# A change to a kernel

A Trainium2 kernel in Tile. Each change is traced through the code before it is run; then its result is given, and at the end why.

## The inputs

From the reference program:

~~~python
D_MODEL = 1024
BATCH = 1
SEQ = 512
DEPTH = 2
DEC_BATCH = 8
DEC_SEQ = 4
PAST_LEN = 1024
PAGE_SIZE = 128
N_HEADS_RET = 4
HD_RET = 128
D_RET = N_HEADS_RET * HD_RET
N_HEADS_ATT = 8
HD_ATT = 64
D_ATT = N_HEADS_ATT * HD_ATT
D_MIX = D_RET + D_ATT
D_IN = 4 * D_RET + 3 * D_ATT
SPLITS = (D_RET, 2 * D_RET, 3 * D_RET, 4 * D_RET, 4 * D_RET + D_ATT, 4 * D_RET + 2 * D_ATT)
DIL_PATTERNS = ((128, 1), (512, 4), (2048, 16))
WIN_MAX = 2048
RET_CHUNK = 128
D_FF = 2816
CONV_W = 3
ROPE_THETA = 10000.0
EPS = 1e-6
kernel_name = "hybrid_retention_dilated_attn_convffn_step"
_drawn_inputs = setup_inputs
def setup_inputs(seed: int = 0) -> dict:
    key = jax.random.key(seed)
    ks = jax.random.split(key, 20)
    f32 = jnp.float32
    nrm = lambda k, shape, scale: scale * jax.random.normal(k, shape, f32)
    w_ctx = min(WIN_MAX, PAST_LEN)
    return {
        "x_prompt": nrm(ks[0], (BATCH, SEQ, D_MODEL), 1.0),
        "x_sample": nrm(ks[1], (DEC_BATCH, DEC_SEQ, D_MODEL), 1.0),
        "cache_win_k": nrm(ks[2], (DEPTH, DEC_BATCH, w_ctx, N_HEADS_ATT, HD_ATT), 1.0),
        "cache_win_v": nrm(ks[3], (DEPTH, DEC_BATCH, w_ctx, N_HEADS_ATT, HD_ATT), 1.0),
        "state_ret": nrm(ks[4], (DEPTH, DEC_BATCH, N_HEADS_RET, HD_RET, HD_RET), 0.5),
        "state_conv": nrm(ks[5], (DEPTH, DEC_BATCH, CONV_W - 1, 2 * D_FF), 0.5),
        "norm1_w": 1.0 + nrm(ks[6], (DEPTH, D_MODEL), 0.02),
        "w_in": nrm(ks[7], (DEPTH, D_MODEL, D_IN), D_MODEL ** -0.5),
        "ret_gn_w": 1.0 + nrm(ks[8], (DEPTH, D_RET), 0.02),
        "w_out": nrm(ks[9], (DEPTH, D_MIX, D_MODEL), D_MIX ** -0.5),
        "norm2_w": 1.0 + nrm(ks[10], (DEPTH, D_MODEL), 0.02),
        "w_up": nrm(ks[11], (DEPTH, D_MODEL, 2 * D_FF), D_MODEL ** -0.5),
        "conv_w": nrm(ks[12], (DEPTH, CONV_W, 2 * D_FF), CONV_W ** -0.5),
        "conv_b": nrm(ks[13], (DEPTH, 2 * D_FF), 0.02),
        "w_down": nrm(ks[14], (DEPTH, D_FF, D_MODEL), D_FF ** -0.5),
        "final_norm_w": 1.0 + nrm(ks[15], (D_MODEL,), 0.02),
    }
def setup_inputs(seed=0):
    import zlib
    import numpy as np
    out = dict(_drawn_inputs(seed))
    spreads = {}
    factors = {'ret_gn_w': 4.656, 'final_norm_w': 8.177, 'conv_b': 4.267}
    for name, (base, spread) in spreads.items():
        noise = np.random.default_rng([zlib.crc32(name.encode()), seed]).standard_normal(out[name].shape)
        drawn = base * np.exp(spread * noise) if base else spread * noise
        out[name] = __import__('jax').numpy.asarray(drawn.astype(out[name].dtype))
    for name, factor in factors.items():
        out[name] = (out[name] * factor).astype(out[name].dtype)
    return out
~~~

## The kernel

This version passes the check below. Parts that the changes do not touch are left out, as marked.

~~~python
from contextlib import ExitStack
import numpy as np
import concourse.bass as bass
import concourse.tile as tile
from concourse import mybir
from concourse._compat import with_exitstack
F32 = mybir.dt.float32
F32R = mybir.dt.float32r
AF = mybir.ActivationFunctionType
OP = mybir.AluOpType
PSUM = bass.MemoryType.PSUM
DEPTH, D, SEQ, NB, T = 2, 1024, 512, 8, 4
PAST = 1024
NT = SEQ + NB * T
HC = NT // 2
PC = SEQ // 2
SC = NB * T // 2
KB = D // 128
ZB = 28
FB = 22
GROUPS = ((0, 5), (5, 10), (10, 14), (14, 18), (18, 22))
EPS = 1e-6
NEG = -1e30
BLK = 562
NBLK = 51
DECAY = [float(np.exp(np.float32(128.0) * np.log1p(-np.exp2(np.float32(-5.0 - h))))) for h in range(4)]
DECAY_S = [float(np.exp(np.float32(4.0) * np.log1p(-np.exp2(np.float32(-5.0 - h))))) for h in range(4)]
CONST = {}
_at = 0
for _n, _w in (("ident", 128), ("pbias", 512), ("sbias", 640), ("nbias", 64), ("dmask", 512), ("qdec", 512),
               ("kdec", 4), ("dmask_s", 128), ("kdec_s", 4), ("qdec_s", 16), ("own", 8)):
    CONST[_n] = (_at, _w)
    _at += _w
NCONST = _at
P_CONV, P_NORM, P_GN = 0, 352, 392
NPAR = 400
SEM = {"pe": 0.22, "act": 0.2, "dve": 0.14, "pool": 0.08, "sp": 0.1}
def need(kind, *aps, banks=0):
    return kind, aps, banks
def free_size(ap):
    n = 1
    for d in ap.shape[1:]:
        n *= d
    return n
class Clock:
    def __init__(self):
        self.now = dict.fromkeys(SEM, 0.0)
        self.dma = 0.0
        self.wrote, self.used = {}, {}
    @staticmethod
    def key(ap):
        return ap.tensor.name
    def when(self, eng, aps):
        t = 0.0
        for ap in aps:
            e, end = self.wrote.get(self.key(ap), (eng, 0.0))
            t = max(t, end if e == eng else end + SEM[eng])
        return t
    def issue(self, eng, outs, ins, cost):
        t = max(self.now[eng], self.when(eng, ins))
        for o in outs:
            for e, end in (self.wrote.get(self.key(o), (eng, 0.0)), self.used.get(self.key(o), (eng, 0.0))):
                if e != eng:
                    t = max(t, end + SEM[eng])
        end = t + cost
        self.now[eng] = end
        for i in ins:
            self.used[self.key(i)] = (eng, end)
        for o in outs:
            self.wrote[self.key(o)] = (eng, end)
class Engine:
    def __init__(self, clock, kind, eng):
        self.clock, self.kind, self.eng = clock, kind, eng
    def __getattr__(self, method):
        f = getattr(self.eng, method)
        def call(*args, **kw):
            aps = [a for a in args if isinstance(a, bass.AP)]
            named = {k: a for k, a in kw.items() if isinstance(a, bass.AP)}
            outs, ins = aps[:1], aps[1:] + [a for k, a in named.items() if k != "accum_out"]
            if "accum_out" in named:
                outs.append(named["accum_out"])
            if method == "tensor_tensor_reduce":
                outs.append(ins.pop())
            self.charge(method, outs, ins, args, kw)
            return f(*args, **kw)
# ... lines 86 to 112 left out
PACE = 0.4
URGENT = ("evac", "norm", "tail", "ffn", "feed")
class Stream:
    def __init__(self, clock, share):
        self.clock = clock
        self.credit = 0.0
        self.share = share
        self.gens = []
        self.banks = 4
        self.block = 0
    def spawn(self, gen, name, first=None):
        g = [gen, name, first or need("if", lambda: True)]
        if name == "norm":
            self.gens.insert(0, g)
        else:
            self.gens.append(g)
    def _run(self, g):
        t = self.clock.now["pe"]
        try:
            g[2] = next(g[0])
        except StopIteration:
            self.gens.remove(g)
        self.credit -= self.clock.now["pe"] - t
    def _ready(self, g, now):
        kind, aps, banks = g[2]
        if kind == "if":
            return aps[0]()
        if banks > self.banks:
            return False
        if kind == "pe":
            return self.clock.when(kind, aps) <= now
        idle = g[1] in URGENT or self.clock.now[kind] <= now + 0.6
        return idle and self.clock.when(kind, aps) <= now + 0.25
    def one(self, gated):
# ... lines 147 to 157 left out
        return piece is not None
    def pump(self, cost=0.0):
        self.credit = min(self.credit + self.share * cost, 4.0)
        while self.one(True):
            pass
    def before(self, aps):
        while self.clock.when("pe", aps) > self.clock.now["pe"] and self.one(False):
            pass
    def until(self, cond):
        while not cond():
            if not self.one(False):
                wait = [g for g in self.gens if g[2][0] != "if" and g[2][2] <= self.banks]
                self._run(min(wait, key=lambda g: self.clock.when(g[2][0], g[2][1])))
    def drain(self, name):
        self.until(lambda: not any(g[1].startswith(name) for g in self.gens))
@with_exitstack
def trunk(ctx: ExitStack, tc: tile.TileContext, xin, w_in, w_out, w_up, w_down, kc, vc, s0, sctx_d, params_d,
# ... lines 175 to 177 left out
    pe, act, dve, pool, sp = (Engine(clock, k, e) for k, e in (
        ("pe", nc.tensor), ("act", nc.scalar), ("dve", nc.vector), ("pool", nc.gpsimd), ("sp", nc.sync)))
    cpool = ctx.enter_context(tc.tile_pool(name="consts", bufs=1))
    wpool = ctx.enter_context(tc.tile_pool(name="weights", bufs=1))
    work = ctx.enter_context(tc.tile_pool(name="work", bufs=1))
    psum = ctx.enter_context(tc.tile_pool(name="psum", bufs=1, space=PSUM))
    ctx.enter_context(tc.manual_schedule())
    st = Stream(clock, 0.8)
    uid = [0]
    def name(s):
        uid[0] += 1
        return f"{s}_{uid[0]}"
    def blk(shape, dt=F32, s="b"):
        return work.tile(shape, dt, name=name(s), tag="blk", bufs=NBLK)
    def PE(*aps, banks=0):
        return need("pe", *aps, banks=banks)
    def EW(eng, *aps):
        return need(eng, *aps)
    def IF(f):
        return need("if", f)
    def store(dst, src):
        def gen():
            sp.dma_start(dst, src)
            return
            yield
        st.spawn(gen(), "store", EW("sp", src))
    rot = {}
    def rotate(t, tag, bufs):
        ends = rot.setdefault(tag, [])
        if len(ends) >= bufs:
            old = clock.key(ends[len(ends) - bufs])
            last = max(clock.used.get(old, ("pe", 0.0)), clock.wrote.get(old, ("pe", 0.0)), key=lambda v: v[1])
            clock.used[clock.key(t)] = last
        ends.append(t)
        return t
    def sec(shape):
        st.banks -= 1
        return psum.tile(shape, F32, name=name("sec"), tag="sec", bufs=4)
    def done(n=1):
        st.banks += n
    def small(shape, s, bufs):
        return work.tile(shape, F32, name=name(s), tag=s, bufs=bufs)
    main = []
    halves = []
    def add_block(src, nk, rhs, evac, pre=None):
        i = len(main)
        parts = [(0, nk)] if nk <= 4 else [(0, (nk + 1) // 2), ((nk + 1) // 2, nk)]
        main.append(dict(src=src, nk=nk, rhs=rhs, evac=evac, pre=pre, first=len(halves), parts=parts))
        for a, b in parts:
            halves.append((i, a, b))
    raw, split = {}, {}
    def load_w(s):
        if s < len(halves):
            i, a, b = halves[s]
            raw[s] = rotate(wpool.tile([128, b - a, 128], F32, name=name("raw"), tag="raw", bufs=6), "raw", 6)
            sp.dma_start(raw[s], main[i]["src"][:, a:b, :])
    def split_w(s):
        if s < len(halves):
            i, a, b = halves[s]
            if i >= len(main) - KB:
                hi, lo = (blk([128, b - a, 128], F32R, n) for n in ("wh", "wl"))
            else:
                hi, lo = (rotate(wpool.tile([128, b - a, 128], F32R, name=name(n), tag=n, bufs=5), n, 5)
                          for n in ("wh", "wl"))
            w = raw.pop(s)
            act.activation(hi, w, AF.Copy)
            dve.tensor_sub(lo, w, hi.bitcast(F32))
            split[s] = (hi, lo)
    x = [cpool.tile([128, 2, HC], F32, name=f"x{n}") for n in range(KB)]
    par = cpool.tile([128, NPAR], F32, name="par")
    ones = cpool.tile([128, 128], F32, name="ones")
    eps = cpool.tile([128, 1], F32, name="eps")
    cst = cpool.tile([128, NCONST], F32, name="cst")
    C = {n: cst[:, a:a + w] for n, (a, w) in CONST.items()}
    ident = C["ident"]
    def load_consts():
        sp.dma_start(cst, consts_d)
    evacs = []
    def main_bank():
        st.until(lambda: len(evacs) < 2)
        return rotate(psum.tile([128, 2, 512], F32, name=name("ps"), tag="main", bufs=2), "main", 2)
    class Norm:
        def __init__(self, idx):
            self.idx = idx
            self.h, self.l = [], []
            self.acc = self.rstd = None
        def weight(self, n):
            return par[:, P_NORM + self.idx * 8 + n:P_NORM + self.idx * 8 + n + 1]
        def feed(self, n):
            if n == 0:
                act.preload_act_table_set("natural_log_exp_and_others")
            sq = blk([128, 2, HC], F32, "sq")
            if n == KB - 1:
                act.activation(sq, x[n], AF.Square)
            w = self.weight(n)
            h = blk([128, 2, HC], F32R, "xh")
            l = blk([128, 2, HC], F32R, "xl")
            act.activation(h, x[n], AF.Copy, scale=w)
            dve.scalar_tensor_tensor(l, x[n], w, h.bitcast(F32), op0=OP.mult, op1=OP.subtract)
            self.h.append(h)
            self.l.append(l)
            if n < KB - 1:
                act.activation(sq, x[n], AF.Square)
            self.add(n, sq)
        def later(self, n):
            def gen():
                self.feed(n)
                return
                yield
            st.spawn(gen(), "feed", EW("act", x[n]))
        def ready(self, n=KB):
            st.until(lambda: len(self.h) >= n)
        def add(self, n, sq):
            if n == 0:
                self.acc = sq
            else:
                (dve if n == KB - 1 else pool).tensor_add(self.acc, self.acc, sq)
        def rsqrt(self, c, ps, r, v, t):
            act.activation(r[:, c], ps[:, :HC], AF.Ln, bias=eps, scale=1.0 / D)
            act.activation(r[:, c], r[:, c], AF.Exp, scale=-0.5)
            dve.tensor_scalar(v[:, c], ps[:, :HC], -0.5 / D, -0.5 * EPS, op0=OP.mult, op1=OP.add)
            yield EW("dve", r)
            dve.tensor_mul(t[:, c], r[:, c], r[:, c])
            yield EW("dve", t)
            dve.tensor_mul(t[:, c], t[:, c], v[:, c])
            yield EW("dve", t)
            dve.scalar_tensor_tensor(r[:, c], t[:, c], 1.5, r[:, c], op0=OP.add, op1=OP.mult)
        def finish(self):
            yield IF(lambda: len(self.h) == KB)
            yield PE(self.acc, banks=2)
            ps = [sec([128, 512]) for c in range(2)]
            for c in range(2):
                pe.matmul(ps[c][:, :HC], lhsT=ones, rhs=self.acc[:, c, :], start=True, stop=True)
            self.acc = None
            r, v, t = (blk([128, 2, HC], F32, s) for s in ("rstd", "var", "tmp"))
            for c in range(2):
                yield EW("act", ps[c])
                yield from self.rsqrt(c, ps[c], r, v, t)
                done()
            self.rstd = r
    class Last(Norm):
        def part(self, n, c, ps):
            if n == 0:
                if c == 0:
                    act.preload_act_table_set("natural_log_exp_and_others")
                self.parts, self.out, self.sq = 0, [], {}
            if n % 2 == 0:
                self.out.append(blk([128, 2, HC], F32, "yo"))
            xc, o = x[n][:, c], self.out[-1]
            dve.tensor_add(xc, xc, ps)
            st.spawn(self.square(n, c, xc, o), "feed", EW("act", xc))
            if n == KB - 1:
                st.spawn(self.tail(c, self.out), "tail")
        def square(self, n, c, xc, o):
            sq = blk([128, HC], F32, "sq")
            act.activation(sq, xc, AF.Square)
            act.activation(o[:, n % 2], xc, AF.Copy, scale=self.weight(n))
            if n == 0:
                self.acc = sq
            elif n < KB - 2:
                (dve if c else pool).tensor_add(self.acc, self.acc, sq)
            else:
                self.sq[n] = sq
            self.parts += 1
            return
            yield
        def tail(self, c, out):
            yield IF(lambda: self.parts >= KB - 2)
            yield PE(self.acc, banks=1)
            p = sec([128, 512])
            pe.matmul(p[:, :HC], lhsT=ones, rhs=self.acc, start=True, stop=False)
            for n in (KB - 2, KB - 1):
                yield IF(lambda: n in self.sq)
                yield PE(self.sq[n])
                pe.matmul(p[:, :HC], lhsT=ones, rhs=self.sq[n], start=False, stop=n == KB - 1)
            yield EW("act", p)
            r, v, t = (blk([128, 1, HC], F32, s) for s in ("rstd", "var", "tmp"))
            yield from self.rsqrt(0, p, r, v, t)
            done()
            for m in (0, 2, 1, 3):
                yield EW("dve", r)
                (pool if m == 1 or c == 0 else dve).tensor_mul(out[m], out[m], r.to_broadcast([128, 2, HC]))
                sp.dma_start(y_o[c, :, 2 * m:2 * m + 2], out[m])
    norms = [[Norm(0), Norm(2)], [Norm(1), Norm(3)], [Last(4)]]
    def rhs_of(norm):
        def get(k):
            norm.ready(k + 1)
            return norm.h[k], norm.l[k]
        return get
    def two(ap, w):
        return ap.rearrange("p (c n) -> p c n", c=2)
    def scaled_out(ps, rstd, dst):
        dve.tensor_mul(two(dst[:, 0:SEQ], PC), ps[:, :, 0:PC], rstd[:, :, 0:PC])
        dve.tensor_mul(two(dst[:, SEQ:NT], SC), ps[:, :, PC:HC], rstd[:, :, PC:HC])
    def rotary_out(ps, cos, sin, half, dst):
        a = blk([128, 2, HC], F32, "ra")
        b = blk([128, 2, HC], F32, "rb")
        dve.tensor_mul(a, ps[:, :, :HC], cos)
        for q in range(0, 128, 2 * half):
            lo, hi = slice(q, q + half), slice(q + half, q + 2 * half)
            dve.tensor_mul(b[lo], ps[hi, :, :HC], sin[hi])
            dve.tensor_mul(b[hi], ps[lo, :, :HC], sin[lo])
        pool.tensor_add(two(dst[:, 0:SEQ], PC), a[:, :, 0:PC], b[:, :, 0:PC])
        pool.tensor_add(two(dst[:, SEQ:NT], SC), a[:, :, PC:HC], b[:, :, PC:HC])
    def rsqrt_small(out, var, n):
        v = small([128, n], "rsv", 2)
        t = small([128, n], "rst", 2)
        act.activation(out, var, AF.Ln, bias=eps)
        act.activation(out, out, AF.Exp, scale=-0.5)
        dve.tensor_scalar(v, var, -0.5, -0.5 * EPS, op0=OP.mult, op1=OP.add)
        yield EW("dve", out)
        dve.tensor_mul(t, out, out)
        dve.tensor_mul(t, t, v)
        dve.scalar_tensor_tensor(out, t, 1.5, out, op0=OP.add, op1=OP.mult)
    def lazy(evac, norm):
        def start(ps):
            def gen():
                yield IF(lambda: norm.rstd is not None)
                yield EW("dve", ps, norm.rstd)
                evac(ps)
                evacs.pop(0)
            evacs.append(ps)
            st.spawn(gen(), "evac")
        return start
    class Layer:
        pass
    def rope_tables(L, l, first):
        def load():
            tabs = []
            for j in (first, first + 1):
                t = blk([128, 2, HC], F32, "rope")
                sp.dma_start(t, rope_d[:, j])
                tabs.append(t)
            L.tab[first] = tabs
        return load
    def fold_tables(L, first, norm):
        for t in L.tab[first]:
            pool.tensor_mul(t, t, norm.rstd)
    def att_pair(L, l, hp):
        q, k, v = L.qa[hp], L.ka[hp], L.va[hp]
        yield PE(v, banks=2)
        ps = sec([128, 4, 128])
# ... lines 420 to 425 left out
        vt = blk([128, 4, 128], F32, "vt")
        act.activation(vt, ps, AF.Copy)
        act.activation(L.vs[:, hp * 128:(hp + 1) * 128], ps2, AF.Copy)
        done(2)
        qs, ks = [], []
        kl = blk([128, SEQ], F32R, "kl")
        for s in range(2):
            r, o = slice(64 * s, 64 * s + 64), slice(64 - 64 * s, 128 - 64 * s)
            kk, qq = blk([128, SEQ], F32R, "kk"), blk([128, SEQ], F32R, "qq")
            yield EW("act", q, k)
            act.activation(qq[r], q[r, :SEQ], AF.Copy)
            act.activation(kk[r], k[r, :SEQ], AF.Copy)
            act.activation(kk[o], k[r, :SEQ], AF.Copy)
            yield EW("dve", qq, kk)
            dve.tensor_sub(qq[o], q[r, :SEQ], qq[r].bitcast(F32))
            dve.tensor_sub(kl[r], k[r, :SEQ], kk[r].bitcast(F32))
            qs.append(qq)
            ks.append(kk)
        del q, k
        L.qa[hp] = L.ka[hp] = None
        for i in range(4):
            yield from att_unit(L, hp, i, qs, ks, kl, vt)
    def att_unit(L, hp, i, qs, ks, kl, vt):
        n = (i + 1) * 128
        ps, pr, ms, pts = [], [], [], []
# ... lines 451 to 495 left out
    def pace(L):
        at = L.base + L.steps * PACE
        L.steps += 1
        return IF(lambda: st.block >= at)
# ... lines 500 to 534 left out
        yield PE(p, banks=2)
        ps = sec([128, 4, 128])
# ... lines 537 to 570 left out
        act.activation(o, po, AF.Copy, scale=m[:, 5:6])
        done()
        yield PE(o, banks=1)
        ps = sec([128, 4, 128])
# ... lines 575 to 582 left out
    def load_k(L, l, g, hp):
        L.kt[g, hp] = []
        for i in range(5):
            t = blk([128, 512], F32, "kt")
            sp.dma_start(t, kc[l, g, hp, i])
            L.kt[g, hp].append(t)
    def load_v(L, l, g, j):
        L.vt[g, j] = []
        for i in range(4):
            t = blk([128, 512], F32, "vt")
            sp.dma_start(t, vc[l, g, j, i])
            L.vt[g, j].append(t)
    def split_cat(L, k):
        h = blk([128, 2, HC], F32R, "ch")
        lo = blk([128, 2, HC], F32R, "cl")
        act.activation(h, L.cat[k], AF.Copy)
        dve.tensor_sub(lo, L.cat[k], h.bitcast(F32))
        L.cath[k] = (h, lo)
        L.cat[k] = None
# ... lines 602 to 609 left out
        yield PE(k, banks=1)
        ps = sec([128, 4, 128])
# ... lines 612 to 615 left out
        act.activation(kd, ps, AF.Copy, scale=C["kdec"][:, h:h + 1])
        done()
        yield PE(v, banks=1)
        ps = sec([128, 4, 128])
# ... lines 620 to 625 left out
        yield PE(k, q, banks=1)
        ps = sec([128, 4, 128])
# ... lines 628 to 634 left out
        yield PE(k, v, q, banks=1)
        ps = sec([32, 4, 128])
# ... lines 637 to 655 left out
        yield PE(kd, vt, banks=1)
        ps = sec([128, 4, 128])
# ... lines 658 to 666 left out
        yield PE(sm, qd, ss, banks=1)
# ... lines 668 to 673 left out
        on = blk([128, 4, 128], F32, "on")
# ... lines 675 to 689 left out
    def ret_gate(L, l, h, on):
        yield PE(on, banks=1)
        ps = sec([128, 4, 128])
        for c in range(4):
            pe.transpose(ps[:, c, :], on[:, c, :], ident)
        yield EW("dve", ps, L.sg[h])
        gw = par[:, P_GN + l * 4 + h:P_GN + l * 4 + h + 1]
        dve.scalar_tensor_tensor(L.cat[h][:, :, 0:PC], ps.rearrange("p (c a) n -> p c (a n)", c=2), gw,
                                 L.sg[h][:, :, 0:PC], op0=OP.mult, op1=OP.mult)
        done()
        L.have.add(("gate", h))
# ... lines 701 to 718 left out
        on = small([128, 128], "so", 1)
# ... lines 720 to 722 left out
        yield PE(on, banks=1)
        ps = sec([128, 128])
# ... lines 725 to 732 left out
    def ret_state(L, l):
        units = [(h, g) for h in range(4) for g in range(2)]
        bds = []
        for i in range(len(units) + 2):
            if i < len(units):
                h, g = units[i]
                bd = work.tile([96, 4, 128], F32R, name=name("bd"), tag="bd", bufs=3)
# ... lines 740 to 754 left out
    def mixer(l):
        L = Layer()
        norm = norms[l][0]
# ... lines 758 to 764 left out
        def begin():
            st.spawn(norm.finish(), "norm")
            rope_tables(L, l, 2)()
            L.qpad = work.tile([128, 4, NB, 32], F32, name=name("qpad"), tag="qpad", bufs=1)
# ... lines 769 to 772 left out
            def pairs(which):
                for hp in which:
                    yield IF(lambda: ("qa", hp) in L.have)
                    yield from att_pair(L, l, hp)
                L.have.add(("pairs", which))
# ... lines 778 to 791 left out
            def heads():
                for h in range(4):
                    yield IF(lambda: ("qr", h) in L.have)
                    yield from ret_head(L, l, h)
                yield IF(lambda: "ret_sample" in L.have)
                for h in range(4):
                    yield IF(lambda: ("gate", h) in L.have)
                    yield EW("act", L.cat[h])
                    split_cat(L, h)
# ... lines 801 to 804 left out
        def start_ret():
            L.qdp = work.tile([128, 4, NB, 32], F32, name=name("qdp"), tag="qpad2", bufs=1)
            pool.memset(L.qdp, 0.0)
            L.k3 = work.tile([96, 4, 128], F32R, name=name("k3"), tag="k3", bufs=1)
            L.v3 = work.tile([96, 4, 128], F32R, name=name("v3"), tag="v3", bufs=1)
            L.vss = small([32, 4, 128], "vss", 1)
            L.sts = small([32, 4, 32], "sts", 1)
        def va(hp):
            def evac(ps):
                if hp == 0:
                    fold_tables(L, 2, norm)
                L.va[hp] = blk([128, NT], F32, "va")
                scaled_out(ps, norm.rstd, L.va[hp])
                store(kv_o[l, 1, hp], L.va[hp])
            return evac
        def ka(hp):
            def evac(ps):
                L.ka[hp] = blk([128, NT], F32, "ka")
                rotary_out(ps, *L.tab[2], 32, L.ka[hp])
                pool.tensor_copy(L.ks[:, hp, :], L.ka[hp][:, SEQ:])
                store(kv_o[l, 0, hp], L.ka[hp])
            return evac
        def qa(hp):
            def evac(ps):
                L.qa[hp] = blk([128, NT], F32, "qa")
                rotary_out(ps, *L.tab[2], 32, L.qa[hp])
                for s in range(2):
                    r = slice(64 * s, 64 * s + 64)
                    c = (2 * hp + s) * T
                    pool.tensor_copy(L.qpad[r, hp, :, c:c + T],
                                     L.qa[hp][r, SEQ:].rearrange("p (b t) -> p b t", b=NB))
                L.cat[4 + hp] = blk([128, 2, HC], F32, "cat")
                L.have.add(("qa", hp))
                if hp == 2:
                    start_ret()
                if hp == 3:
                    L.tab.pop(2)
                    rope_tables(L, l, 0)()
                    fold_tables(L, 0, norm)
            return evac
        def g(h):
            def evac(ps):
                L.sg[h] = blk([128, 2, HC], F32, "sg")
                dve.tensor_mul(L.sg[h], ps[:, :, :HC], norm.rstd)
                if h == 3:
                    for i in range(4):
                        act.activation(L.sg[i], L.sg[i], AF.Silu)
                    act.preload_act_table_set("natural_log_exp_and_others")
                    L.have.add("sg")
            return evac
        def vr(h):
            def evac(ps):
                L.vr[h] = blk([128, NT], F32, "vr")
                scaled_out(ps, norm.rstd, L.vr[h])
            return evac
        def kr(h):
            def evac(ps):
                L.kr[h] = blk([128, NT], F32, "kr")
                rotary_out(ps, *L.tab[0], 64, L.kr[h])
            return evac
        def qr(h):
            def evac(ps):
                L.qr[h] = blk([128, NT], F32, "qr")
                rotary_out(ps, *L.tab[0], 64, L.qr[h])
                L.cat[h] = blk([128, 2, HC], F32, "catr")
                L.have.add(("qr", h))
                if h == 3:
                    L.tab.pop(0)
            return evac
        rhs = rhs_of(norm)
        order = []
        for hp in range(4):
            order += [(24 + hp, va(hp)), (20 + hp, ka(hp)), (16 + hp, qa(hp))]
        for h in range(4):
            order += [(8 + h, vr(h)), (4 + h, kr(h)), (h, qr(h))]
        for h in range(4):
            order.append((12 + h, g(h)))
        for n, (zb, evac) in enumerate(order):
            add_block(w_in[l, zb], KB, rhs, lazy(evac, norm), pre=begin if n == 0 else None)
        def pre_att():
            norm.h, norm.l = [], []
            st.drain(f"att{l}")
            for h in range(4):
                L.s0[h] = []
                for g in range(2):
                    t = blk([128, 4, 128], F32, "s0")
                    sp.dma_start(t, s0[l, h, :, g * 4:g * 4 + 4, :])
                    L.s0[h].append(t)
            L.have.add("s0")
            st.spawn(ret_state(L, l), f"rt{l}", IF(lambda: "ret" in L.have))
        def pre_ret():
            for k in range(4, 8):
                L.cath[k] = None
            st.drain(f"ret{l}")
            L.have.add("ret")
        n2 = norms[l][1]
        def add_att(n):
            return lambda ps: dve.tensor_add(x[n], x[n], ps[:, :, :HC])
        def add_ret(n):
            def evac(ps):
                dve.tensor_add(x[n], x[n], ps[:, :, :HC])
                n2.later(n)
            return evac
        for n in range(KB):
            add_block(w_out[l, n, :, 4:8, :], 4, lambda k: L.cath[4 + k], add_att(n),
                      pre=pre_att if n == 0 else None)
        for n in range(KB):
            add_block(w_out[l, n, :, 0:4, :], 4, lambda k: L.cath[k], add_ret(n), pre=pre_ret if n == 0 else None)
    def ffn(l):
        norm, nxt = norms[l][1], norms[l + 1][0]
        F = Layer()
        F.y, F.g = {}, {}
        rhs = rhs_of(norm)
        def begin():
            st.spawn(norm.finish(), "norm")
            F.ctx, F.last = [], []
            for s in range(2):
                t = blk([128, FB, NB, 2], F32, "ctx")
                sp.dma_start(t, sctx_d[l, :, s * FB:(s + 1) * FB])
                F.ctx.append(t)
                F.last.append(blk([128, FB, 18], F32, "last"))
        def conv(ps, s, j):
            yield IF(lambda: norm.rstd is not None)
            yield EW("dve", ps, norm.rstd)
            blkno = s * FB + j
            u = blk([128, BLK], F32, "u")
            us = u[:, 514:562].rearrange("p (b j) -> p b j", j=6)
            pool.memset(u[:, 0:2], 0.0)
            pool.tensor_copy(us[:, :, 0:2], F.ctx[s][:, j])
            dve.tensor_mul(two(u[:, 2:514], PC), ps[:, :, 0:PC], norm.rstd[:, :, 0:PC])
            dve.tensor_mul(u[:, 514:562].rearrange("p (c b j) -> p c b j", c=2, j=6)[:, :, :, 2:6],
                           ps[:, :, PC:HC].rearrange("p c (b t) -> p c b t", t=T),
                           norm.rstd[:, :, PC:HC].rearrange("p c (b t) -> p c b t", t=T))
            w = [par[:, P_CONV + (l * 44 + blkno) * 4 + j:P_CONV + (l * 44 + blkno) * 4 + j + 1] for j in range(4)]
            c = blk([128, BLK - 2], F32, "c")
            act.activation(c, u[:, 2:562], AF.Identity, bias=w[3], scale=w[2])
            pool.tensor_copy(F.last[s][:, j, 0:2], u[:, 512:514])
            pool.tensor_copy(F.last[s][:, j, 2:18].rearrange("p (b j) -> p b j", j=2), us[:, :, 4:6])
            evacs.pop(0)
            yield EW("dve", c)
            dve.scalar_tensor_tensor(c, u[:, 1:561], w[1], c, op0=OP.mult, op1=OP.add)
            dve.scalar_tensor_tensor(c, u[:, 0:560], w[0], c, op0=OP.mult, op1=OP.add)
            yield EW("act", c)
            if s == 0:
                act.activation(c, c, AF.Silu)
                F.g[j] = c
                return
            yield IF(lambda: j in F.g)
            g = F.g.pop(j)
            yield EW("pool", c, g)
            y = blk([128, 2, HC], F32, "y")
            pool.tensor_mul(y[:, :, 0:PC], two(g[:, 0:512], PC), two(c[:, 0:512], PC))
            tail = lambda t: t[:, 512:560].rearrange("p (c b j) -> p c b j", c=2, j=6)[:, :, :, 2:6]
            pool.tensor_mul(y[:, :, PC:HC].rearrange("p c (b t) -> p c b t", t=T), tail(g), tail(c))
            yield EW("act", y)
            h = blk([128, 2, HC], F32R, "yh")
            act.activation(h, y, AF.Copy)
            yield EW("dve", h)
            lo = blk([128, 2, HC], F32R, "yl")
# ... lines 964 to 969 left out
        def up(s, j):
            def evac(ps):
                evacs.append(ps)
                st.spawn(conv(ps, s, j), "ffn")
            return evac
        def down(n, last):
            def evac(ps):
                dve.tensor_add(x[n], x[n], ps[:, :, :HC])
                if last:
                    nxt.later(n)
            return evac
        def add_up(gi):
            for j in range(*GROUPS[gi]):
                add_block(w_up[l, j], KB, rhs, up(0, j), pre=begin if j == 0 else None)
                add_block(w_up[l, FB + j], KB, rhs, up(1, j))
        def add_down(gi):
            a, b = GROUPS[gi]
            last = gi == len(GROUPS) - 1
            def free():
                st.drain("ffn" if last else "none")
                for j in range(*GROUPS[gi - 1]):
                    F.y.pop(j)
            for n in range(KB):
                add_block(w_down[l, n, :, a:b, :], b - a, lambda k, a=a: F.y[a + k], down(n, last),
                          pre=free if n == 0 and gi else None)
        add_up(0)
        for gi in range(1, len(GROUPS)):
            add_up(gi)
            add_down(gi - 1)
        add_down(len(GROUPS) - 1)
    for l in range(DEPTH):
        mixer(l)
        ffn(l)
    sp.dma_start(par, params_d)
    dve.memset(ones, 1.0)
    dve.memset(eps, EPS)
    sp.dma_start(x[0], xin[:, 0])
    sp.dma_start(x[1], xin[:, 1])
    load_w(0)
    for n in range(2, KB):
        sp.dma_start(x[n], xin[:, n])
    for s in range(1, 6):
        load_w(s)
    load_consts()
    norms[0][0].feed(0)
    split_w(0)
    for n in range(1, 4):
        norms[0][0].feed(n)
    split_w(1)
    for n in range(4, KB):
        norms[0][0].feed(n)
    split_w(2)
    passes = ((0, 0), (0, 1), (1, 0))
    for i, b in enumerate(main[:-KB]):
        st.block = i
        if b["pre"]:
            b["pre"]()
        nk = b["nk"]
        ps = main_bank()
        parts = []
        for pi, (a, e) in enumerate(b["parts"]):
            s = b["first"] + pi
            parts.append((s, range(a, e)))
        for s, ks in parts:
            load_w(s + 6)
            split_w(s + 3)
            w = split.pop(s)
            for k in ks:
                r = b["rhs"](k)
                st.before([*w, *r])
                for j, (wi, ri) in enumerate(passes):
                    for c in range(2):
                        pe.matmul(ps[:, c, :HC], lhsT=w[wi][:, k - ks[0], :], rhs=r[ri][:, c, :],
                                  start=k == 0 and j == 0, stop=k == nk - 1 and j == 2)
                st.pump(0.7)
        b["evac"](ps)
        st.pump()
    main[-KB]["pre"]()
    for c in range(2):
        for n, b in enumerate(main[-KB:]):
            s, nk = b["first"], b["nk"]
            if c == 0:
                load_w(s + 6)
                split_w(s + 3)
            ps = main_bank()
            w = split[s]
            for k in range(nk):
                r = b["rhs"](k)
                st.before([*w, *r])
                for j, (wi, ri) in enumerate(passes):
                    pe.matmul(ps[:, 0, :HC], lhsT=w[wi][:, k, :], rhs=r[ri][:, c, :],
                              start=k == 0 and j == 0, stop=k == nk - 1 and j == 2)
                st.pump(0.35)
            norms[DEPTH][0].part(n, c, ps[:, 0, :HC])
            st.pump()
    st.drain("")
def _tables():
    f = np.float32
    lg = np.log1p(-np.exp2(f(-5.0) - np.arange(4, dtype=f))).astype(f)
    out = np.zeros((128, NCONST), f)
    def put(n, a):
        o, w = CONST[n]
        out[:a.shape[0], o:o + w] = a.reshape(a.shape[0], w)
    put("ident", np.eye(128, dtype=f))
    i, j = np.arange(128)[:, None], np.arange(128)[None, :]
    def bias(count):
        c = np.maximum(count, 1).astype(np.float64)
        return np.where(count > 0, 8.0 * np.log(c), NEG).astype(f)
    d = i - j
    four, sixteen = (d % 4 == 0).astype(int), (d % 16 == 0).astype(int)
    far = four + sixteen
    put("pbias", np.concatenate([bias(far), bias(far), bias((d <= 0) + far), bias((d >= 0) * (1 + far))], axis=1))
    t = np.arange(128)[:, None] % 4
    old = np.arange(128)
    pos = np.concatenate([512 + np.arange(512), (old // 4) * 16 + old % 4])[None, :]
    dist = PAST + t - pos
    count = (dist <= 128).astype(int) + ((dist % 4 == 0) & (dist <= 512)) + ((dist % 16 == 0) & (dist <= 2048))
    put("sbias", bias(count))
    nb = np.zeros((128, 2, NB * T), int)
    for g in range(2):
        for q in range(128):
            for tt in range(q % T + 1):
                nb[q, g, (4 * g + q // 32) * T + tt] = 1 + 2 * (tt == q % T)
    put("nbias", bias(nb))
    scale = f(128 ** -0.5)
    diff = (j - i).astype(f)
    dm = np.stack([np.where(diff >= 0, np.exp(np.maximum(diff, 0) * lg[h]), 0) * scale for h in range(4)], axis=1)
    put("dmask", dm.astype(f))
    put("qdec", np.broadcast_to(np.exp((np.arange(128, dtype=f) + 1)[None, None, :] * lg[None, :, None]),
                                (128, 4, 128)).astype(f))
    put("kdec", (np.exp((f(127) - np.arange(128, dtype=f))[:, None] * lg[None, :]) * scale).astype(f))
    a = np.arange(32)
    same = (a[:, None] // T) == (a[None, :] // T)
    ds = (a[None, :] - a[:, None]).astype(f)
    put("dmask_s", np.stack([np.where(same & (ds >= 0), np.exp(np.maximum(ds, 0) * lg[h]), 0) * scale
                             for h in range(4)], axis=1).astype(f))
    put("kdec_s", (np.exp((f(T - 1) - (a % T).astype(f))[:, None] * lg[None, :]) * scale).astype(f))
    put("qdec_s", np.broadcast_to(np.exp((np.arange(T, dtype=f) + 1)[None, None, :] * lg[None, :, None]),
                                  (128, 4, T)).astype(f))
    put("own", np.concatenate([a[:, None] // T == np.arange(NB)[None, :]] * 3).astype(f))
    rope = np.zeros((128, 4, 2, HC), f)
    p = np.arange(NT)
    p = np.where(p < SEQ, p, PAST + (p - SEQ) % T).astype(f)
    for first, half in ((0, 64), (2, 32)):
        e = (-np.arange(half, dtype=f) / f(half)).astype(f)
        inv = np.power(10000.0, e.astype(np.float64)).astype(f)
        ang = (p[None, :] * inv[:, None]).astype(f).astype(np.float64)
        cos, sin = _chunk(np.cos(ang).astype(f)), _chunk(np.sin(ang).astype(f))
        rope[:, first] = np.concatenate([cos] * (128 // half))
        rope[:, first + 1] = np.concatenate([sin, -sin] * (64 // half))
    return out, rope
def _chunk(a):
    p = a[..., :SEQ].reshape(a.shape[:-1] + (2, PC))
    s = a[..., SEQ:].reshape(a.shape[:-1] + (2, SC))
    return np.concatenate([p, s], axis=-1)
def _layout(i):
    g = {k: np.asarray(v) for k, v in i.items()}
    a = {}
    tok = np.concatenate([g["x_prompt"].reshape(SEQ, D), g["x_sample"].reshape(NB * T, D)])
    a["xin"] = _chunk(tok.T.reshape(KB, 128, NT).transpose(1, 0, 2))
    def w(n):
        m = g[n]
        return m.reshape(DEPTH, m.shape[1] // 128, 128, m.shape[2] // 128, 128).transpose(0, 3, 2, 1, 4)
    for n in ("w_in", "w_out", "w_up", "w_down"):
        a[n] = w(n)
    old = np.arange(128)
    old = (old // 4) * 16 + old % 4
    k, v = g["cache_win_k"], g["cache_win_v"]
    k = k.reshape(DEPTH, 2, 4, PAST, 4, 128).transpose(0, 1, 4, 2, 5, 3)
    ko = k[..., old].transpose(0, 1, 2, 4, 3, 5).reshape(DEPTH, 2, 4, 1, 128, 512)
    a["kc"] = np.concatenate([k[..., 512:], ko], axis=3)
    v = v.reshape(DEPTH, 2, 4, PAST, 512)
    vn = v[:, :, :, 512:].reshape(DEPTH, 2, 4, 4, 128, 512).transpose(0, 1, 3, 2, 4, 5)
    a["vc"] = np.concatenate([vn, v[:, :, None, :, old]], axis=2)
    a["s0"] = g["state_ret"].transpose(0, 2, 3, 1, 4)
    a["sctx"] = g["state_conv"].reshape(DEPTH, NB, 2, 2 * FB, 128).transpose(0, 4, 3, 1, 2)
    cw = np.concatenate([g["conv_w"], g["conv_b"][:, None]], axis=1).reshape(DEPTH, 4, 2 * FB, 128)
    norm = np.concatenate([g["norm1_w"], g["norm2_w"], g["final_norm_w"][None]]).reshape(5, KB, 128)
    gn = g["ret_gn_w"].reshape(DEPTH, 4, 128)
    a["params"] = np.concatenate([cw.transpose(3, 0, 2, 1).reshape(128, -1), norm.transpose(2, 0, 1).reshape(128, -1),
                                  gn.transpose(2, 0, 1).reshape(128, -1)], axis=1)
    a["consts"], a["rope"] = _tables()
    return {n: np.ascontiguousarray(v, dtype=np.float32) for n, v in a.items()}
_INS = ["xin", "w_in", "w_out", "w_up", "w_down", "kc", "vc", "s0", "sctx", "params", "consts", "rope"]
_OUTS = {"y_o": (2, 128, KB, HC), "kv_o": (DEPTH, 2, 4, 128, NT), "pret_o": (DEPTH, 4, 128, 128),
         "sret_o": (DEPTH, 4, 128, NB, 128), "conv_o": (DEPTH, 128, 2 * FB, 18)}
def kernel(**inputs):
    import concourse.bacc as bacc
    from concourse.bass_utils import run_bass_kernel_spmd as run
    arrays = _layout(inputs)
    nc = bacc.Bacc("TRN2", target_bir_lowering=False, num_devices=1)
    args = [nc.dram_tensor(n, arrays[n].shape, F32, kind="ExternalInput").ap() for n in _INS]
    args += [nc.dram_tensor(n, s, F32, kind="ExternalOutput").ap() for n, s in _OUTS.items()]
    with tile.TileContext(nc) as tc:
        trunk(tc, *args)
    r = run(nc, [{n: arrays[n] for n in _INS}], core_ids=[0]).results[0]
    y, kv, pret, sret, conv = (np.asarray(r[n]) for n in _OUTS)
    y = y.transpose(1, 2, 0, 3)
    y = np.concatenate([y[..., :PC].reshape(128, KB, SEQ), y[..., PC:].reshape(128, KB, NB * T)], axis=-1)
    y = y.transpose(2, 1, 0).reshape(NT, D)
    kv = kv.transpose(0, 1, 4, 2, 3).reshape(DEPTH, 2, NT, 8, 64)
    kvp, kvs = kv[:, :, :SEQ], kv[:, :, SEQ:].reshape(DEPTH, 2, NB, T, 8, 64)
    conv = conv.transpose(0, 3, 2, 1).reshape(DEPTH, 18, 2 * FB * 128)
    return (y[:SEQ].reshape(1, SEQ, D), y[SEQ:].reshape(NB, T, D), kvp[:, 0][:, None], kvp[:, 1][:, None],
            pret[:, None], conv[:, None, :2], kvs[:, 0], kvs[:, 1], sret.transpose(0, 3, 1, 2, 4),
            conv[:, 2:].reshape(DEPTH, NB, 2, 2 * FB * 128))
~~~

## The check

Each version is built for the chip and then run in the instruction-level simulator with its race detector on. The run must end, and the outputs must be finite and agree with the reference within bounds. A version can fail by a data race, a semaphore race, a deadlock, NaN or inf, wrong values, a read of memory that it has not written, or a refusal by the build. The simulator fills memory that was never written with NaN and refuses most reads of bytes that still belong to an earlier tile. Tile gives a tile its slot at its first write; tiles of one tag take their slots in the order in which the code first writes them, while other ready work may be reordered; a deadlock over slots is found when the kernel is built.

## Change 1, to the kernel above

~~~diff
--- before.py
+++ after.py
@@ -32,8 +32,10 @@
     CONST[_n] = (_at, _w)
     _at += _w
 NCONST = _at
-P_CONV, P_NORM, P_GN = 0, 352, 392
-NPAR = 400
+P_NORM, P_GN = 0, 40
+NPAR = 48
+NCONV = 352
+EARLY = 640
 SEM = {"pe": 0.22, "act": 0.2, "dve": 0.14, "pool": 0.08, "sp": 0.1}
 def need(kind, *aps, banks=0):
     return kind, aps, banks
@@ -245,13 +247,12 @@
             split[s] = (hi, lo)
     x = [cpool.tile([128, 2, HC], F32, name=f"x{n}") for n in range(KB)]
     par = cpool.tile([128, NPAR], F32, name="par")
+    taps = cpool.tile([128, NCONV], F32, name="taps")
     ones = cpool.tile([128, 128], F32, name="ones")
     eps = cpool.tile([128, 1], F32, name="eps")
-    cst = cpool.tile([128, NCONST], F32, name="cst")
-    C = {n: cst[:, a:a + w] for n, (a, w) in CONST.items()}
+    cst = [cpool.tile([128, n], F32, name="cst") for n in (EARLY, NCONST - EARLY)]
+    C = {n: cst[0][:, a:a + w] if a < EARLY else cst[1][:, a - EARLY:a - EARLY + w] for n, (a, w) in CONST.items()}
     ident = C["ident"]
-    def load_consts():
-        sp.dma_start(cst, consts_d)
     evacs = []
     def main_bank():
         st.until(lambda: len(evacs) < 2)
@@ -263,12 +264,7 @@
             self.acc = self.rstd = None
         def weight(self, n):
             return par[:, P_NORM + self.idx * 8 + n:P_NORM + self.idx * 8 + n + 1]
-        def feed(self, n):
-            if n == 0:
-                act.preload_act_table_set("natural_log_exp_and_others")
-            sq = blk([128, 2, HC], F32, "sq")
-            if n == KB - 1:
-                act.activation(sq, x[n], AF.Square)
+        def scale(self, n):
             w = self.weight(n)
             h = blk([128, 2, HC], F32R, "xh")
             l = blk([128, 2, HC], F32R, "xl")
@@ -276,9 +272,27 @@
             dve.scalar_tensor_tensor(l, x[n], w, h.bitcast(F32), op0=OP.mult, op1=OP.subtract)
             self.h.append(h)
             self.l.append(l)
-            if n < KB - 1:
+        def feed(self, n):
+            if n == 0:
+                act.preload_act_table_set("natural_log_exp_and_others")
+            sq = blk([128, 2, HC], F32, "sq")
+            if n == KB - 1:
+                act.activation(sq, x[n], AF.Square)
+                self.scale(n)
+            else:
+                self.scale(n)
                 act.activation(sq, x[n], AF.Square)
             self.add(n, sq)
+        def square(self, n):
+            sq = blk([128, 2, HC], F32, "sq")
+            if n < 4:
+                pool.tensor_mul(sq, x[n], x[n])
+            else:
+                act.activation(sq, x[n], AF.Square)
+            if n == 0:
+                self.acc = sq
+            else:
+                (pool if n < 4 else dve).tensor_add(self.acc, self.acc, sq)
         def later(self, n):
             def gen():
                 self.feed(n)
@@ -389,9 +403,19 @@
         dve.tensor_mul(t, out, out)
         dve.tensor_mul(t, t, v)
         dve.scalar_tensor_tensor(out, t, 1.5, out, op0=OP.add, op1=OP.mult)
-    def lazy(evac, norm):
+    def lazy(evac, norm, copy=False):
         def start(ps):
-            def gen():
+            def gen(ps=ps):
+                if copy:
+                    raw_ps = blk([128, 2, HC], F32, "ev")
+                    yield EW("act", ps)
+                    act.activation(raw_ps, ps[:, :, :HC], AF.Copy)
+                    ps = raw_ps
+                    evacs.pop(0)
+                    yield IF(lambda: norm.rstd is not None)
+                    yield EW("dve", ps, norm.rstd)
+                    evac(ps)
+                    return
                 yield IF(lambda: norm.rstd is not None)
                 yield EW("dve", ps, norm.rstd)
                 evac(ps)
@@ -880,7 +904,7 @@
         for h in range(4):
             order.append((12 + h, g(h)))
         for n, (zb, evac) in enumerate(order):
-            add_block(w_in[l, zb], KB, rhs, lazy(evac, norm), pre=begin if n == 0 else None)
+            add_block(w_in[l, zb], KB, rhs, lazy(evac, norm, l == 0 and n == 0), pre=begin if n == 0 else None)
         def pre_att():
             norm.h, norm.l = [], []
             st.drain(f"att{l}")
@@ -935,7 +959,7 @@
             dve.tensor_mul(u[:, 514:562].rearrange("p (c b j) -> p c b j", c=2, j=6)[:, :, :, 2:6],
                            ps[:, :, PC:HC].rearrange("p c (b t) -> p c b t", t=T),
                            norm.rstd[:, :, PC:HC].rearrange("p c (b t) -> p c b t", t=T))
-            w = [par[:, P_CONV + (l * 44 + blkno) * 4 + j:P_CONV + (l * 44 + blkno) * 4 + j + 1] for j in range(4)]
+            w = [taps[:, (l * 44 + blkno) * 4 + j:(l * 44 + blkno) * 4 + j + 1] for j in range(4)]
             c = blk([128, BLK - 2], F32, "c")
             act.activation(c, u[:, 2:562], AF.Identity, bias=w[3], scale=w[2])
             pool.tensor_copy(F.last[s][:, j, 0:2], u[:, 512:514])
@@ -1000,47 +1024,73 @@
     for l in range(DEPTH):
         mixer(l)
         ffn(l)
-    sp.dma_start(par, params_d)
+    first = norms[0][0]
+    act.preload_act_table_set("natural_log_exp_and_others")
     dve.memset(ones, 1.0)
     dve.memset(eps, EPS)
-    sp.dma_start(x[0], xin[:, 0])
-    sp.dma_start(x[1], xin[:, 1])
-    load_w(0)
-    for n in range(2, KB):
-        sp.dma_start(x[n], xin[:, n])
-    for s in range(1, 6):
-        load_w(s)
-    load_consts()
-    norms[0][0].feed(0)
-    split_w(0)
-    for n in range(1, 4):
-        norms[0][0].feed(n)
-    split_w(1)
+    sp.dma_start(par, params_d[:, :NPAR])
+    start = (("x", 0), ("w", 0), ("x", 1), ("w", 2), ("x", 2), ("x", 3), ("w", 1), ("x", 4), ("w", 3), ("x", 5),
+             ("x", 6), ("x", 7))
+    for what, n in start:
+        if what == "x":
+            sp.dma_start(x[n], xin[:, n])
+        else:
+            load_w(n)
+    load_w(4)
+    load_w(5)
+    for what, n in start:
+        if what == "x":
+            first.scale(n)
+            if n < 4:
+                first.square(n)
+        else:
+            split_w(n)
     for n in range(4, KB):
-        norms[0][0].feed(n)
-    split_w(2)
+        first.square(n)
     passes = ((0, 0), (0, 1), (1, 0))
-    for i, b in enumerate(main[:-KB]):
-        st.block = i
+    def products(b, ps, k, w, k0):
+        r = b["rhs"](k)
+        st.before([*w, *r])
+        for j, (wi, ri) in enumerate(passes):
+            for c in range(2):
+                pe.matmul(ps[:, c, :HC], lhsT=w[wi][:, k - k0, :], rhs=r[ri][:, c, :],
+                          start=k == 0 and j == 0, stop=k == b["nk"] - 1 and j == 2)
+    main[0]["pre"]()
+    sp.dma_start(cst[0], consts_d[:, :EARLY])
+    ps = [main_bank() for _ in range(2)]
+    for k in range(KB):
+        if k == KB // 2:
+            load_w(6)
+            load_w(7)
+            split_w(4)
+        for n in range(2):
+            s = 2 * n + k // 4
+            products(main[n], ps[n], k, split[s], k // 4 * 4)
+            if k % 4 == 3:
+                split.pop(s)
+            st.pump(0.7)
+    load_w(8)
+    load_w(9)
+    split_w(5)
+    split_w(6)
+    sp.dma_start(cst[1], consts_d[:, EARLY:])
+    sp.dma_start(taps, params_d[:, NPAR:])
+    for n in range(2):
+        main[n]["evac"](ps[n])
+    del ps
+    st.pump()
+    for i, b in enumerate(main[2:-KB]):
+        st.block = i + 2
         if b["pre"]:
             b["pre"]()
-        nk = b["nk"]
         ps = main_bank()
-        parts = []
         for pi, (a, e) in enumerate(b["parts"]):
             s = b["first"] + pi
-            parts.append((s, range(a, e)))
-        for s, ks in parts:
             load_w(s + 6)
             split_w(s + 3)
             w = split.pop(s)
-            for k in ks:
-                r = b["rhs"](k)
-                st.before([*w, *r])
-                for j, (wi, ri) in enumerate(passes):
-                    for c in range(2):
-                        pe.matmul(ps[:, c, :HC], lhsT=w[wi][:, k - ks[0], :], rhs=r[ri][:, c, :],
-                                  start=k == 0 and j == 0, stop=k == nk - 1 and j == 2)
+            for k in range(a, e):
+                products(b, ps, k, w, a)
                 st.pump(0.7)
         b["evac"](ps)
         st.pump()
@@ -1146,8 +1196,8 @@
     cw = np.concatenate([g["conv_w"], g["conv_b"][:, None]], axis=1).reshape(DEPTH, 4, 2 * FB, 128)
     norm = np.concatenate([g["norm1_w"], g["norm2_w"], g["final_norm_w"][None]]).reshape(5, KB, 128)
     gn = g["ret_gn_w"].reshape(DEPTH, 4, 128)
-    a["params"] = np.concatenate([cw.transpose(3, 0, 2, 1).reshape(128, -1), norm.transpose(2, 0, 1).reshape(128, -1),
-                                  gn.transpose(2, 0, 1).reshape(128, -1)], axis=1)
+    a["params"] = np.concatenate([norm.transpose(2, 0, 1).reshape(128, -1), gn.transpose(2, 0, 1).reshape(128, -1),
+                                  cw.transpose(3, 0, 2, 1).reshape(128, -1)], axis=1)
     a["consts"], a["rope"] = _tables()
     return {n: np.ascontiguousarray(v, dtype=np.float32) for n, v in a.items()}
 _INS = ["xin", "w_in", "w_out", "w_up", "w_down", "kc", "vc", "s0", "sctx", "params", "consts", "rope"]
~~~

### Trace

1. The diff, hunk by hunk.
   - Constants: `P_NORM, P_GN = 0, 40`, `NPAR = 48`, `NCONV = 352`, `EARLY = 640`.
   - Tiles in `cpool` (bufs=1): `par` shrinks to 48 columns and `taps` takes 352. `cst` becomes a list of two tiles, both with `name="cst"`. `C` maps into one or the other, and `load_consts` goes.
   - `Norm`: `scale` is split out of `feed`, and `square` is new (pool for n<4, ACT and DVE above).
   - `lazy` gains `copy`, an ACT evacuation of PSUM into a `blk` tile. It is used by layer 0, block 0.
   - `conv` reads `taps`.
   - Start: new DMA order, and blocks 0 and 1 are interleaved over k on the two `main` slots. The main loop then runs from block 2.
   - `_layout`: norm, gn, then conv columns.

2. Parameter columns. Norm holds 5*8 = 40 columns, gn 2*4 = 8, conv 2*44*4 = 352. `params_d[:, :NPAR]` brings 48 columns and `params_d[:, NPAR:]` brings 352, which is the width of `taps`. The gn read is at 40 + l*4 + h, at most 47. The largest `taps` index is (44+43)*4+3 = 351. `taps` is written before the loop over `main[2:-KB]`, and the first `conv` comes from an FFN block in that loop. The columns agree.

3. Split of the constants. `ident` is [0,128) and `pbias` [128,640), so `EARLY = 640` is exactly the start of `sbias`. No field straddles the cut, and `own` ends at NCONST. The slice arithmetic is right.

4. Allocation of the two pieces. Is each given its own storage? The line is `cst = [cpool.tile([128, n], F32, name="cst") for n in (EARLY, NCONST - EARLY)]`. No tag is passed, and the pool has `bufs=1`. A tile without a tag takes its name as its tag, and tiles of one tag share `bufs` slots. The kernel itself bears this out: the eight x tiles also come from one comprehension in this bufs=1 pool and all live to the end. Their names `x0`..`x7` are what keep them apart. The cst pieces both have the name `cst`, so there is one slot, sized to the larger piece, for two tiles.

5. Lifetimes in that slot. The first write of piece 0 is `sp.dma_start(cst[0], consts_d[:, :EARLY])`, after `main[0]["pre"]()`. The first write of piece 1 is `sp.dma_start(cst[1], consts_d[:, EARLY:])`, after the eight k trips. Piece 1 gets the slot only when every accessor of piece 0 has finished.

   Piece 0 holds `ident`, read by `pe.transpose(ps[:, c, :], on[:, c, :], ident)` in `ret_gate`. That stream is traced for both layers, long after the write of piece 1.

6. Can the later readers of piece 0 finish before piece 1 is written? `ret_gate` of head 0 needs `L.sg[0]`, the evacuation of the `g` blocks, which are 12 to 15 in zb and come last in `order`. Their weights come by `load_w(s + 6)` on `sp`, traced after the piece 1 DMA under `manual_schedule`. So the DMA of piece 1 waits for the last `ident` read, while that read needs weight loads queued behind it on the same engine. Readers of piece 1 are interleaved too: `kd` in `ret_head` is scaled by `C["kdec"]`, which lies past 640, and its output feeds work that ends in the `ident` transposes of `ret_gate`. The wait closes on itself on every schedule, and the builder finds such slot cycles.

7. Weight order in the opening. Loads are 0, 2, 1, 3, 4, 5, which fill six raw slots. Splits follow 0, 2, 1, 3. At k=4, `load_w(6)` and `load_w(7)` reuse the raw slots of 0 and 2, already split. `split_w(4)` takes the fifth `wh`/`wl` slot.

   After k=7, `split_w(5)` takes the slot of 0 and `split_w(6)` that of 2, both popped at k=3. Block 2 starts at s=4: `load_w(10)`, `split_w(7)` into the slot of 1, popped at k=7. Every release precedes its reuse.

8. PSUM. Two `main_bank()` calls use both `main` slots (two banks each), with `evacs` empty. Each `ps[n][:, c, :HC]` stays within one bank, 272*4 = 1088 bytes. The start flag falls at k=0, j=0 in each bank, and interleaving two blocks touches different banks. `norm.finish` takes `sec` banks, which are separate. Block 2's `main_bank` runs `st.until(lambda: len(evacs) < 2)`, and each generator pops once. No accumulation group is disturbed.

9. The squares. `square(0)` sets `acc`, pool adds n=1..3, DVE adds n=4..7, and Tile orders the read-modify-writes. The operands are SBUF fp32, legal on pool. `finish` waits for eight `h` entries in Python, all made before it is spawned, and its matmul reads the final `acc`. This closes.

10. The copied evacuation. `raw_ps` has shape [128, 2, HC], so `scaled_out` slices it as before. Could `ka(0)` run its evacuation before `va(0)` has called `fold_tables(L, 2, norm)`? Generator 0 has an extra ACT stage, and generator 1 only waits for `norm.rstd` and `EW("dve", ps, norm.rstd)`. If `rstd` were already ready when both are spawned, `ka(0)` could be traced first and read unfolded tables, giving finite wrong keys. The order of choice is in `one`, which is left out, so this stays a possibility that depends on the modelled clock.

11. Weighing. Step 10 is possible and shows only in a finished run. Steps 4 to 6 hold whatever the schedule and come at build time: two live constants tiles share one tag with one slot, and the second waits for a release of the first that depends on it. A rejection of the repeated name is a lesser possibility. The forecast is a deadlock over the `cst` slot, found when the kernel is built.

Verdict before the run: it deadlocks (chance of passing: 7 in 100).

### Result

The version deadlocked.

~~~text
DeadlockException: Deadlock detected!
Tile cst_82 (needed by I-317, InstDMACopy from kernel.py::87) is waiting for a slot of tag 'cst' (without tag= or offset=, a tile's tag is its name) of pool 'consts' (bufs=1); all of that tag's slots are held by cst_81.
If the tiles on a line above must be live at the same time, raise bufs= for their tag or give some of them another tag.
  line 1213, in kernel: with tile.TileContext(nc) as tc:
~~~

## Trying a fix

Steps 4 to 6 found this fault. The message's cst_82 is the piece written by I-317, and cst_81, the piece with `ident`, holds the one slot of tag `cst` in pool `consts` (bufs=1). Both pieces must live together, so each needs its own name and thereby its own tag.

~~~diff
--- before.py
+++ after.py
@@ -251,5 +251,5 @@
     ones = cpool.tile([128, 128], F32, name="ones")
     eps = cpool.tile([128, 1], F32, name="eps")
-    cst = [cpool.tile([128, n], F32, name="cst") for n in (EARLY, NCONST - EARLY)]
+    cst = [cpool.tile([128, n], F32, name=f"cst{i}") for i, n in enumerate((EARLY, NCONST - EARLY))]
     C = {n: cst[0][:, a:a + w] if a < EARLY else cst[1][:, a - EARLY:a - EARLY + w] for n, (a, w) in CONST.items()}
     ident = C["ident"]
~~~

With names `cst0` and `cst1` the pieces take separate slots, together as wide as the old single tile, and `par` with `taps` also still sums to 400 columns, so these add no real space. What remains is the order of the copied evacuation against `ka(0)` from step 10, and the demand for `blk` slots near the start, which now holds one `ev` tile more. Both look unlikely to fail, since `rstd` comes late. Chance of passing: 85 in 100.

The patched version passed the check.

The run confirms that two names give two tags and clear the deadlock. The patch cures the fault, adds no ordering and gives up nothing of the change. It does not prove the order of `va(0)` and `ka(0)` in general. The forecast's "since `rstd` comes late" rests partly on left-out lines of the stream. No printed line repeats the slip, and the patched version was not run on a chip.

## Why change 1 failed

The deciding rule is that a tile without `tag=` or `offset=` takes its name as its tag, and all tiles of one tag share that tag's `bufs` slots (here the pool's `bufs=1`, since the tiles pass none of their own), whatever Python variable holds them. It comes from how Tile assigns slots and is stated in the message itself. Before the change a single tile written by a single DMA held every constant, so nothing competed for its slot.

On a chip. The build stops while the instructions are being ordered, so no program exists and nothing reaches a chip.

The trace in hindsight. The forecast was right. Step 4 decided it, by reading the repeated name against `bufs=1` and the distinct `x{n}` names; steps 5 and 6 followed the slot to the cycle. One link of step 6 is loose. `ret_gate` of head 0 does need `L.sg[0]`, but inside it the transposes read only `on` and `ident`, and `L.sg[h]` is read by the `dve.scalar_tensor_tensor` after them. The `ident` read of head 0 therefore depends on later weight loads through `on`, not through `L.sg[0]` as data. The conclusion of the step stands. The recounts agree: 48 and 352 parameter columns, largest tap index 351, cut at 640, 1088 bytes per accumulator half. Step 6 leans on `ret_head`, partly left out, and on the order of the `sp` queue; the message confirms the slot and its holder, not that path. Step 10 raised a second doubt, `ka(0)` evacuating before `fold_tables`, and rested on left-out lines of `one`. The patched version has the same code there, and its pass shows only that the order did no harm in that run.

To carry over. When one tile is split into several, check which of the new tiles share a tag, given or taken from the name. If more of them must be live at once than the tag has `bufs` slots, give some of them another name or tag, or raise `bufs`.
